# A change to a kernel

A Trainium2 kernel in raw Bass. Each change is traced through the code before it is run; then its result is given, and at the end why.

## The inputs

From the reference program:

~~~python
D_MODEL = 1024
BATCH = 1
SEQ = 256
DEPTH = 1
CONV_DIM = D_MODEL
CONV_WIDTH = 3
N_HEADS = 16
HEAD_DIM = 64
ATTN_DIM = N_HEADS * HEAD_DIM
MOBA_BLOCK = 256
TOP_BLOCKS = 3
Q_CHUNK = 32
ROPE_THETA = 10000.0
IN_PROJ_DIM = 3 * CONV_DIM + 3 * ATTN_DIM + 2 * D_MODEL
N_EXPERTS = 32
TOP_K = 4
D_FF = D_MODEL
SWIGLU_LIMIT = 7.0
SWIGLU_ALPHA = 1.702
MOE_BLOCK = 128
EPS = 1e-5
kernel_name = "hybrid_gated_conv_moba_moe_block"
_drawn_inputs = setup_inputs
def setup_inputs(seed: int = 0) -> dict:
    key = jax.random.key(seed)
    ks = jax.random.split(key, 16)
    f32 = jnp.float32
    nrm = lambda k, shape, fan_in: jax.random.normal(k, shape, f32) * (fan_in ** -0.5)
    return {
        "x": jax.random.normal(ks[0], (BATCH, SEQ, D_MODEL), f32),
        "norm_mix_g": 1.0 + 0.02 * jax.random.normal(ks[1], (D_MODEL,), f32),
        "w_in": nrm(ks[2], (D_MODEL, IN_PROJ_DIM), D_MODEL),
        "conv_w": nrm(ks[3], (CONV_WIDTH, CONV_DIM), CONV_WIDTH),
        "w_conv_out": nrm(ks[4], (CONV_DIM, D_MODEL), CONV_DIM),
        "w_attn_out": nrm(ks[5], (ATTN_DIM, D_MODEL), ATTN_DIM),
        "w_out": nrm(ks[6], (D_MODEL, D_MODEL), D_MODEL),
        "norm_ffn_g": 1.0 + 0.02 * jax.random.normal(ks[7], (D_MODEL,), f32),
        "router_w": nrm(ks[8], (D_MODEL, N_EXPERTS), D_MODEL),
        "router_b": 0.01 * jax.random.normal(ks[9], (N_EXPERTS,), f32),
        "w_gate_up": nrm(ks[10], (N_EXPERTS, D_MODEL, 2 * D_FF), D_MODEL),
        "b_gate_up": 0.02 * jax.random.normal(ks[11], (N_EXPERTS, 2 * D_FF), f32),
        "w_down": nrm(ks[12], (N_EXPERTS, D_FF, D_MODEL), D_FF),
        "b_down": 0.02 * jax.random.normal(ks[13], (N_EXPERTS, D_MODEL), f32),
        "norm_final_g": 1.0 + 0.02 * jax.random.normal(ks[14], (D_MODEL,), f32),
    }
def setup_inputs(seed=0):
    import zlib
    import numpy as np
    out = dict(_drawn_inputs(seed))
    spreads = {}
    factors = {'b_gate_up': 5.658, 'b_down': 6.434, 'norm_final_g': 2.879}
    for name, (base, spread) in spreads.items():
        noise = np.random.default_rng([zlib.crc32(name.encode()), seed]).standard_normal(out[name].shape)
        drawn = base * np.exp(spread * noise) if base else spread * noise
        out[name] = __import__('jax').numpy.asarray(drawn.astype(out[name].dtype))
    for name, factor in factors.items():
        out[name] = (out[name] * factor).astype(out[name].dtype)
    return out
~~~

## The kernel

This version passes the check below. Parts that the changes do not touch are left out, as marked.

~~~python
from contextlib import ExitStack
import numpy as np
import concourse.bass as bass
from concourse import mybir
F32 = mybir.dt.float32
F32R = mybir.dt.float32r
I32 = mybir.dt.int32
ALU = mybir.AluOpType
ACT = mybir.ActivationFunctionType
AX_X = mybir.AxisListType.X
P = 128
D = 1024
SEQ = 256
HEADS = 16
HEAD_DIM = 64
EXPERTS = 32
TOP_K = 4
D_FF = 1024
EPS = 1e-5
SWIGLU_LIMIT = 7.0
SWIGLU_ALPHA = 1.702
ROPE_THETA = 10000.0
SCALE = HEAD_DIM ** -0.5
KC = D // P
TT = SEQ // P
HALF = 512
PAIRS = HEADS // 2
COLS = 256
UNIT = KC * COLS
RING = 8
AHEAD = 2
SLOTS = 64
FIRST_SLOT = 0
PASSES = (FIRST_SLOT + SEQ + SLOTS - 1) // SLOTS
MASKED = -3.0e38
ROUTE_STEPS = 2
GROUPS = [("q", 3 * D), ("k", 4 * D), ("v", 5 * D), ("conv_c", D), ("conv_x", 2 * D), ("conv_b", 0),
          ("gate_conv", 6 * D), ("gate_attn", 7 * D)]
PER_GROUP = D // COLS
IN_UNITS = [(g, i, c0 + i * COLS) for g, c0 in GROUPS for i in range(PER_GROUP)]
OUT_UNITS = [(g, i, i * COLS) for g in ("conv_out", "attn_out", "w_out") for i in range(PER_GROUP)]
MIX_UNITS = IN_UNITS + OUT_UNITS
N_MIX = len(MIX_UNITS)
ATTN_FROM = 3 * PER_GROUP
GU_UNITS = KC
DOWN_UNITS = KC // 2
EXPERT_UNITS = GU_UNITS + DOWN_UNITS
LATE = 6
OWN = 3
PAD = -3.4e38
TAKEN = 3.4e38
BY_ACT = ("q", "k", "v", "conv_c", "gate_conv", "gate_attn")
TABLE = {}
_at = 0
for _name, _n in (("ident", P), ("before", P), ("ones", P), ("causal", P), ("cos", SEQ), ("sin", SEQ),
                  ("slot", 2 * SLOTS)):
    TABLE[_name] = (_at, _at + _n)
    _at += _n
TABLE_COLS = _at
def constants():
    t = np.zeros((P, TABLE_COLS), np.float32)
    def put(name, a):
        lo, hi = TABLE[name]
        t[:, lo:hi] = a
# ... lines 65 to 76 left out
def build(nc, x, table, norm_mix_g, w_in, conv_w, w_conv_out, w_attn_out, w_out, norm_ffn_g, router_w,
          router_b, w_gate_up, b_gate_up, w_down, b_down, norm_final_g, out):
    with ExitStack() as ctx:
        def sb(name, shape, dt=F32):
            return ctx.enter_context(nc.sbuf_tensor(name, shape, dt))
        def sem(name):
            return ctx.enter_context(nc.semaphore(name))
        ring = sb("ring", [P, RING, UNIT])
        with ExitStack() as mixing:
            def early(name, shape):
                return mixing.enter_context(nc.sbuf_tensor(name, shape, F32R))
# ... lines 88 to 93 left out
        ring_late = sb("ring_late", [P, LATE, UNIT])
        b_gu = sb("b_gu", [P, 2 * D_FF])
        b_dn = sb("b_dn", [P, D])
        g_fin = sb("g_fin", [P, D])
        tab = sb("tab", [P, TABLE_COLS])
        h_tok = sb("h_tok", [P, TT, D])
        n_tok = sb("n_tok", [P, TT, D])
        q_feat = sb("q_feat", [P, PAIRS, SEQ])
        area_a = sb("area_a", [P, 2 * KC * SEQ])
        area_b = sb("area_b", [P, KC * SEQ])
        area_c = sb("area_c", [P, KC, SEQ + 2])
        area_d = sb("area_d", [P, 4 * SEQ + 12 * P])
# ... lines 106 to 110 left out
        stat = sb("stat", [P, 8])
# ... lines 112 to 121 left out
        top0 = sb("top0", [P, TT])
        first = sb("first", [P, TT])
        chosen = sb("chosen", [P, TT, EXPERTS])
        weight = sb("weight", [P, TT, EXPERTS])
        weight_t = sb("weight_t", [P, SEQ])
        part_sum = sb("part_sum", [P, TT, PER_GROUP])
        slot_of = sb("slot_of", [P, TT, EXPERTS + 1])
        most = sb("most", [P, 1])
        most_i = sb("most_i", [P, 1], I32)
        def tb(name, lo=0, n=None):
            a, b = TABLE[name]
            return tab[:, a + lo:(b if n is None else a + lo + n)]
        k_feat = area_a[:, :].rearrange("p (j h s) -> p j h s", j=PAIRS, h=2)
# ... lines 135 to 143 left out
        square = area_b[:, 0:D]
        def part(area, at, n):
            return area[:, at:at + n]
        gate_sb = part(area_a, 0, HALF)
        up_sb = part(area_a, HALF, HALF)
        sig_sb = part(area_a, 2 * HALF, HALF)
        act_sb = part(area_a, 3 * HALF, HALF)
        y_sb = part(area_a, 4 * HALF, 2 * HALF).rearrange("p (n c) -> p n c", n=2)
        scat_sb = part(area_a, 6 * HALF, SEQ).rearrange("p (t c) -> p t c", t=TT)
        act_t = part(area_b, 0, HALF).rearrange("p (c s) -> p c s", c=4)
        xg_sb = part(area_b, HALF, HALF)
        xg_t = part(area_b, 2 * HALF, HALF).rearrange("p (c s) -> p c s", c=4)
        onehot = part(area_b, 3 * HALF, TT * SLOTS).rearrange("p (t s) -> p t s", t=TT)
        whot = part(area_b, 3 * HALF + TT * SLOTS, TT * P).rearrange("p (t s) -> p t s", t=TT)
        pick = part(area_b, 3 * HALF + TT * (SLOTS + P), SLOTS)
        ps = ctx.enter_context(nc.psum_tensor("ps", [P, 8, HALF], F32))
        GATE, UP, Y0, Y1 = 0, 1, 2, 3
        ACT_T, SCAT_T, XG, XG_T = GATE, UP, Y0, Y1
# ... lines 162 to 165 left out
        bias_in = sem("bias_in")
        slot_in = [sem(f"slot_in{i}") for i in range(RING)]
        unit_used = sem("unit_used")
# ... lines 169 to 171 left out
        lo_dve = sem("lo_dve")
        lo_pool = sem("lo_pool")
        full_ready = sem("full_ready")
        a_hi_ready = sem("a_hi_ready")
        a_lo_ready = sem("a_lo_ready")
        a_lo_dve = sem("a_lo_dve")
        b_hi_ready = sem("b_hi_ready")
        b_lo_ready = sem("b_lo_ready")
        own_in = [sem(f"own_in{i}") for i in range(OWN)]
        late_in = [sem(f"late_in{i}") for i in range(LATE)]
        zeroed = sem("zeroed")
        bias_zeroed = sem("bias_zeroed")
        ones_ready = sem("ones_ready")
        squared = sem("squared")
# ... lines 186 to 199 left out
        attn_taken = sem("attn_taken")
        routed = sem("routed")
        logit_step = sem("logit_step")
# ... lines 203 to 218 left out
        scat_flipped = sem("scat_flipped")
        scat_ready = sem("scat_ready")
        y0_ready = sem("y0_ready")
        y1_ready = sem("y1_ready")
        scattered = sem("scattered")
        summed = sem("summed")
        final_h = sem("final_h")
        weighted = sem("weighted")
        feat_ready_dve = sem("feat_ready_dve")
        final_ready = sem("final_ready")
        stored = sem("stored")
        block = ctx.enter_context(nc.Block())
        def wait_unit(eng, n):
            eng.wait_ge(slot_in[n % RING], 16 * (n // RING + 1))
        def place(it, u):
            if isinstance(it, int) and it == 0:
                if u in (0, 1, 10):
                    i = (0, 1, 10).index(u)
                    buf = (area_d[:, 0:UNIT], q_feat[:].rearrange("p c s -> p (c s)"),
                           area_c[:].rearrange("p c s -> p (c s)")[:, 0:UNIT])[i]
                    return buf, own_in[i], 16
                if u == 11:
                    return ring_late[:, 0, :], late_in[0], 16
                n = N_MIX + u - 2
                return ring[:, n % RING, :], slot_in[n % RING], 16 * (n // RING + 1)
            if u < LATE - 1:
                return ring_late[:, u + 1, :], late_in[u + 1], it * 16
            n = N_MIX + u - (LATE - 1)
            return ring[:, n % RING, :], slot_in[n % RING], (it + n // RING + 1) * 16
        def wait_expert_unit(eng, it, u):
            _, landed, value = place(it, u)
            eng.wait_ge(landed, value)
        def taken(n):
            by_act = MIX_UNITS[n][0] in BY_ACT
            count = sum((m[0] in BY_ACT) == by_act for m in MIX_UNITS[:n + 1])
            return (taken_act if by_act else taken_dve), count
        def expert_passes(eng, start, body, finish, begun=0):
            start(0)
            with eng.Fori(begun, EXPERTS) as e:
                body(0, e)
            finish(0)
            eng.wait_ge(route_step, ROUTE_STEPS)
            count = eng.value_load(most_i[0:1, 0:1], min_val=0, max_val=2 * SEQ)
            with eng.If(count > SLOTS):
                with eng.Fori(1, PASSES) as r:
                    start(r)
                    with eng.Fori(0, EXPERTS) as e:
                        body(r, e)
                    finish(r)
        def nothing(r):
            pass
        @block.sync
        def _(sp):
            mix_dram = {"conv_out": w_conv_out, "attn_out": w_attn_out, "w_out": w_out}
            def load_unit(n):
                name, _, c0 = MIX_UNITS[n]
                src = mix_dram.get(name, w_in)[:, c0:c0 + COLS].rearrange("(k p) n -> p k n", p=P)
                if n >= RING:
                    sp.wait_ge(lo_dve, n - RING + 1)
                    sp.wait_ge(lo_pool, n - RING + 1)
                sp.dma_start(ring[:, n % RING, :].rearrange("p (k n) -> p k n", k=KC), src).then_inc(
                    slot_in[n % RING], 16)
            for t in range(TT):
                sp.dma_start(h_tok[:, t, :], x[t * P:(t + 1) * P, :]).then_inc(x_in[t], 16)
            load_unit(0)
            sp.dma_start(tab[:], table).then_inc(table_in, 16)
            sp.dma_start(g_mix[:], norm_mix_g).then_inc(gain_in, 16)
            load_unit(1)
            sp.dma_start(taps[:], conv_w).then_inc(small_in, 16)
            sp.dma_start(r_w[:], router_w.rearrange("(k p) e -> p k e", p=P)).then_inc(small_in, 16)
            sp.dma_start(r_b[:], router_b).then_inc(small_in, 16)
            sp.dma_start(g_ffn[:], norm_ffn_g.partition_broadcast(P)).then_inc(small_in, 16)
            for n in range(2, N_MIX):
                load_unit(n)
            def load_expert_unit(it, e, u):
                buf, landed, _ = place(it, u)
                if u < GU_UNITS:
                    src = w_gate_up[bass.ds(e, 1), u * P:(u + 1) * P, :].rearrange("e p n -> (e p) n")
                else:
                    src = w_down[bass.ds(e, 1), :, :].rearrange(
                        "e (h c p) n -> c p (e h) n", h=2, c=DOWN_UNITS)[u - GU_UNITS]
                    buf = buf.rearrange("p (h n) -> p h n", h=2)
                sp.dma_start(buf, src).then_inc(landed, 16)
            def start(r):
                if not isinstance(r, int):
                    return
                for u in range(EXPERT_UNITS):
                    if u == 0:
                        sp.wait_ge(attn_taken, PAIRS)
                    elif u == 1:
                        sp.wait_ge(a_hi_ready, 5)
                        sp.wait_ge(a_lo_ready, 3)
                    elif u < 10:
                        sp.wait_ge(lo_dve, N_MIX + u - 2 - RING + 1)
                        sp.wait_ge(lo_pool, N_MIX + u - 2 - RING + 1)
                    elif u == 10:
                        sp.wait_ge(b_hi_ready, 8)
                        sp.wait_ge(b_lo_ready, 8)
                    else:
                        sp.wait_ge(unit_used, N_MIX)
                    load_expert_unit(0, 0, u)
                for u in range(EXPERT_UNITS):
                    if u >= LATE - 1:
                        sp.wait_ge(unit_used, N_MIX + u - (LATE - 1) + 2 + 1)
                    load_expert_unit(1, 1, u)
            def body(r, e):
                it = r * EXPERTS + e
                for u in range(EXPERT_UNITS):
                    sp.wait_ge(unit_used, it * EXPERT_UNITS + (N_MIX + u + 1 - EXPERT_UNITS))
                    load_expert_unit(it, e, u)
            expert_passes(sp, start, body, nothing, begun=2)
            for t in range(TT):
                sp.wait_ge(final_ready, t + 1)
                sp.dma_start(out[t * P:(t + 1) * P, :], n_tok[:, t, :]).then_inc(stored, 16)
            sp.wait_ge(stored, 16 * TT)
        @block.gpsimd
        def _(pool):
            def lo_half(n):
                pool.wait_ge(hi_done, n + 1)
                pool.tensor_tensor(w_lo[:, n % AHEAD, UNIT // 2:], ring[:, n % RING, UNIT // 2:],
                                   w_hi[:, n % AHEAD, UNIT // 2:].bitcast(F32), ALU.subtract).then_inc(lo_pool, 1)
            pool.memset(area_a[:], 0.0).then_inc(zeroed, 1)
            pool.memset(area_c[:, :, 0:2], 0.0).then_inc(zeroed, 1)
            pool.memset(weight_t[:], 0.0).then_inc(zeroed, 1)
            pool.memset(logit[:, :, EXPERTS:], PAD).then_inc(zeroed, 1)
            lo_half(0)
            for b in range(2):
                pool.wait_ge(a_hi_ready, b + 1)
                two = slice(2 * b, 2 * b + 2)
                pool.tensor_tensor(a_lo[:, two, :], n_feat[:, two, :], a_hi[:, two, :].bitcast(F32),
                                   ALU.subtract).then_inc(a_lo_ready, 1)
            lo_half(1)
            for n in range(N_MIX):
                name, i, _ = MIX_UNITS[n]
                if n == N_MIX - PER_GROUP:
                    pool.wait_ge(unit_used, n)
                    pool.memset(b_gu[:], 0.0).then_inc(bias_zeroed, 1)
                    pool.memset(b_dn[:], 0.0).then_inc(bias_zeroed, 1)
                    pool.wait_ge(bias_zeroed, 2)
                    pool.dma_start(b_gu[0:EXPERTS, :], b_gate_up).then_inc(bias_in, 16)
                    pool.dma_start(b_dn[0:EXPERTS, :], b_down).then_inc(bias_in, 16)
                    pool.dma_start(g_fin[:], norm_final_g.partition_broadcast(P)).then_inc(bias_in, 16)
                if n == N_MIX - 1:
                    pool.wait_ge(*taken(n - PER_GROUP))
                    pool.memset(y_sb[:, 0, :], 0.0).then_inc(y0_ready, 1)
                    pool.memset(y_sb[:, 1, :], 0.0).then_inc(y1_ready, 1)
                    pool.memset(scat_sb, 0.0).then_inc(scat_ready, 1)
                if n + AHEAD < N_MIX:
                    lo_half(n + AHEAD)
                if name == "conv_b":
                    pool.wait_ge(b_hi_ready, i + 1)
                    two = slice(2 * i, 2 * i + 2)
                    pool.tensor_tensor(b_lo[:, two, :], conv[:, two, :], b_hi[:, two, :].bitcast(F32),
                                       ALU.subtract).then_inc(b_lo_ready, 1)
                if n == len(IN_UNITS) - 1:
                    pool.wait_ge(a_hi_ready, 5)
                    pool.tensor_tensor(a_lo[:], q_feat[:], a_hi[:].bitcast(F32), ALU.subtract).then_inc(a_lo_ready, 1)
        @block.tensor
        def _(pe):
            def flip_norm():
                for c in range(KC):
                    for t in range(TT):
                        at = (c % 2) * SEQ + t * P
                        mm = pe.transpose(ps[:, 2 + c // 2, at:at + P], n_tok[:, t, c * P:(c + 1) * P], tb("ident"))
                mm.then_inc(flipped, 1)
# ... lines 384 to 407 left out
            def score(j):
                pe.wait_ge(roped, PER_GROUP + j // 2 + 1)
                if j >= 1:
                    pe.wait_ge(exp_done, j)
                pe.matmul(ps[:, 2, 0:SEQ].rearrange("p (h s) -> p h s", h=2), q_feat[:, j, 0:P],
                          k_feat[:, j, :, 0:P], start=True, stop=True)
                mm = pe.matmul(ps[:, 3, :].rearrange("p (h s) -> p h s", h=2), q_feat[:, j, P:SEQ],
                               k_feat[:, j, :, :], start=True, stop=True)
                mm.then_inc(scored, 1)
            def flip_prob(j):
                pe.wait_ge(prob_ready, j + 1)
                if j >= 1:
                    pe.wait_ge(prob_t_ready, j)
                for h in range(2):
                    for b in range(3):
                        mm = pe.transpose(ps[:, 4 + h, b * P:(b + 1) * P], prob[:, h, b * P:(b + 1) * P],
                                          tb("ident"))
                mm.then_inc(prob_flipped, 1)
# ... lines 426 to 466 left out
            mm.then_inc(routed, 1)
            pe.wait_ge(logit_step, 1)
            for t in range(TT):
                mm = pe.transpose(ps[:, 1, t * P:(t + 1) * P], logit_f[:, t * P:(t + 1) * P], tb("ident"))
# ... lines 471 to 473 left out
            for lo, first_op in ((1, "before"), (2, "ones")):
                pe.matmul(ps[:, 2, lo * EXPERTS:(lo + 1) * EXPERTS], tb("ones"), chosen[:, 0, :],
                          start=True, stop=False)
                mm = pe.matmul(ps[:, 2, lo * EXPERTS:(lo + 1) * EXPERTS], tb(first_op), chosen[:, 1, :],
                               start=False, stop=True)
            mm.then_inc(routed, 1)
            def start_result():
                pe.wait_ge(weighted, 1)
                for t in range(TT):
                    mm = pe.transpose(ps[0:EXPERTS, 0, t * P:(t + 1) * P], weight[:, t, :], tb("ident"))
                mm.then_inc(routed, 1)
                pe.wait_ge(bias_in, 16 * 3)
                pe.wait_ge(logit_step, 3)
                for t in range(TT):
                    for n in range(2):
                        mm = pe.matmul(ps[:, 4 + 2 * t + n, :], weight_t[:, t * P:(t + 1) * P],
                                       b_dn[:, n * HALF:(n + 1) * HALF], start=True, stop=True)
                mm.then_inc(scat_flipped, 1)
            def gather(g, busy):
                pe.wait_ge(onehot_ready, g)
                pe.wait_ge(y0_ready, busy)
                for t in range(TT):
                    for n in range(2):
                        mm = pe.matmul(ps[n * SLOTS:(n + 1) * SLOTS, XG, :], onehot[:, t, :],
                                       n_tok[:, t, n * HALF:(n + 1) * HALF], start=(t == 0), stop=(t == TT - 1),
                                       skip_group_check=True)
                mm.then_inc(gathered, 1)
            def flip_gathered(g, busy):
                pe.wait_ge(xg_ready, g)
                pe.wait_ge(y1_ready, busy)
                for c in range(4):
                    mm = pe.transpose(ps[:, XG_T, c * P:(c + 1) * P], xg_sb[:, c * P:(c + 1) * P], tb("ident"))
                mm.then_inc(xg_flipped, 1)
            def scatter(t, n, restart=False):
                return pe.matmul(ps[:, 4 + 2 * t + n, :], scat_sb[:, t, :], y_sb[:, n, :],
                                 start=restart, stop=True, skip_group_check=True)
            def start(r):
                g = r * (EXPERTS + 1) + 1
                gather(g, r * EXPERTS + 1)
                flip_gathered(g, r * EXPERTS + 1)
                if isinstance(r, int):
                    start_result()
                    body(0, 0)
                else:
                    for t in range(TT):
                        for n in range(2):
                            scatter(t, n, restart=True)
            def body(r, e):
                it = r * EXPERTS + e
                g = r * (EXPERTS + 1) + e + 1
                pe.wait_ge(pick_ready, g)
                pe.wait_ge(act_t_ready, it + 1)
                pe.wait_ge(scat_ready, it + 1)
                for b in range(2):
                    for h in range(2):
                        lo = b * D_FF + h * HALF
                        pe.matmul(ps[h * SLOTS:(h + 1) * SLOTS, GATE + b, :], pick, b_gu[:, lo:lo + HALF],
                                  start=True, stop=False, skip_group_check=True)
                pe.wait_ge(xg_t_ready, g)
                for k in range(GU_UNITS):
                    wait_expert_unit(pe, it, k)
                    for b in range(2):
                        for h in range(2):
                            lo = b * D_FF + h * HALF
                            mm = pe.matmul(ps[h * SLOTS:(h + 1) * SLOTS, GATE + b, :],
                                           xg_t[:, k % 4, (k // 4) * SLOTS:(k // 4 + 1) * SLOTS],
                                           place(it, k)[0][:, lo:lo + HALF],
                                           start=False, stop=(k == GU_UNITS - 1), skip_group_check=True)
                    mm.then_inc(unit_used, 1)
                    if k == 0:
                        scatter_waits(it + 1)
                        for t in range(TT):
                            for n in range(2):
                                scatter(t, n)
                gather(g + 1, it + 1)
                flip_gathered(g + 1, it + 1)
                pe.wait_ge(act_ready, it + 1)
                for c in range(4):
                    mm = pe.transpose(ps[:, ACT_T, c * P:(c + 1) * P], act_sb[:, c * P:(c + 1) * P], tb("ident"))
                mm.then_inc(act_flipped, 1)
                pe.wait_ge(whot_ready, it + 1)
                for t in range(TT):
                    mm = pe.transpose(ps[:, SCAT_T, t * P:(t + 1) * P], whot[:, t, :], tb("ident"))
                mm.then_inc(scat_flipped, 1)
                pe.wait_ge(act_t_ready, it + 2)
                pe.wait_ge(xg_t_ready, g + 1)
                for j in range(DOWN_UNITS):
                    wait_expert_unit(pe, it, GU_UNITS + j)
                    for n in range(2):
                        for h in range(2):
                            lo = h * D + n * HALF
                            mm = pe.matmul(ps[h * SLOTS:(h + 1) * SLOTS, Y0 + n, :],
                                           act_t[:, j, h * SLOTS:(h + 1) * SLOTS],
                                           place(it, GU_UNITS + j)[0][:, lo:lo + HALF],
                                           start=(j == 0), stop=(j == DOWN_UNITS - 1), skip_group_check=True)
                    mm.then_inc(unit_used, 1)
            def scatter_waits(n):
                pe.wait_ge(y0_ready, n)
                pe.wait_ge(y1_ready, n)
                pe.wait_ge(scat_ready, n)
            def finish(r):
                scatter_waits((r + 1) * EXPERTS + 1)
                for t in range(TT):
                    for n in range(2):
                        scatter(t, n).then_inc(scattered, 1)
            expert_passes(pe, start, body, finish, begun=1)
        @block.scalar
        def _(act):
            def load_root_table():
                act.wait_ge(ones_ready, 1)
                act.activation(spare[:, 1:2], spare[:, 0:1], ACT.Sqrt)
            def squares(t):
                act.activation(square, h_tok[:, t, :], ACT.Square,
                               accum_out=stat[:, t:t + 1]).then_inc(squared, 1)
            def hi(n):
                wait_unit(act, n)
                if n >= AHEAD:
                    act.wait_ge(unit_used, n - AHEAD + 1)
                act.copy(w_hi[:, n % AHEAD, :], ring[:, n % RING, :]).then_inc(hi_done, 1)
            def root(n):
                act.wait_ge(meaned, n)
                act.activation(stat[:, 4:4 + TT], stat[:, 2:2 + TT], ACT.Sqrt).then_inc(rooted, 1)
            def take(n):
                name, i, _ = MIX_UNITS[n]
                act.wait_ge(unit_used, n + 1)
                src = ps[:, n % 2, :].rearrange("p (m s) -> p m s", m=2)
                if name in ("q", "k"):
# ... lines 601 to 626 left out
            def take_prob_t(j):
                act.wait_ge(prob_flipped, j + 1)
                if j >= 1:
                    act.wait_ge(attended, j)
                act.copy(prob_t, ps[:, 4:6, 0:3 * P]).then_inc(prob_t_ready, 1)
# ... lines 632 to 640 left out
            for n in range(N_MIX):
# ... lines 642 to 657 left out
                if name == "w_out":
                    act.wait_ge(*taken(n))
                    for t in range(TT):
                        at = (i * TT + t) * COLS
                        act.activation(area_a[:, at:at + COLS], h_tok[:, t, i * COLS:(i + 1) * COLS], ACT.Square,
                                       accum_out=part_sum[:, t, i:i + 1]).then_inc(squared, 1)
                s = n - ATTN_FROM
                if 0 <= s < PAIRS:
# ... lines 666 to 672 left out
            act.wait_ge(routed, 1)
            act.activation(logit_f[:], ps[:, 0, 0:SEQ], ACT.Identity, bias=r_b[:, 0:1]).then_inc(logit_step, 1)
            act.wait_ge(route_step, 1)
            for t in range(TT):
                last = act.activation(weight[:, t, :], logit[:, t, 0:EXPERTS], ACT.Exp, bias=top0[:, t:t + 1])
            last.then_inc(logit_step, 1)
            def start(r):
                g = r * (EXPERTS + 1) + 1
                act.wait_ge(gathered, g)
                act.copy(xg_sb, ps[:, XG, :]).then_inc(xg_ready, 1)
                act.wait_ge(xg_flipped, g)
                act.copy(xg_t, ps[:, XG_T, :].rearrange("p (c s) -> p c s", c=4)).then_inc(xg_t_ready, 1)
                if isinstance(r, int):
                    act.wait_ge(routed, 4)
                    act.wait_ge(zeroed, 3)
                    act.copy(weight_t[0:EXPERTS, :], ps[0:EXPERTS, 0, 0:SEQ]).then_inc(logit_step, 1)
            def body(r, e):
                it = r * EXPERTS + e
                g = r * (EXPERTS + 1) + e + 1
                act.wait_ge(gate_ready, it + 1)
                act.activation(sig_sb, gate_sb, ACT.Sigmoid, scale=SWIGLU_ALPHA).then_inc(sig_ready, 1)
                act.wait_ge(gathered, g + 1)
                act.copy(xg_sb, ps[:, XG, :]).then_inc(xg_ready, 1)
                act.wait_ge(xg_flipped, g + 1)
                act.copy(xg_t, ps[:, XG_T, :].rearrange("p (c s) -> p c s", c=4)).then_inc(xg_t_ready, 1)
                act.wait_ge(act_flipped, it + 1)
                act.copy(act_t, ps[:, ACT_T, :].rearrange("p (c s) -> p c s", c=4)).then_inc(act_t_ready, 1)
                act.wait_ge(scat_flipped, it + 2)
                act.copy(scat_sb, ps[:, SCAT_T, 0:SEQ].rearrange("p (t s) -> p t s", t=TT)).then_inc(scat_ready, 1)
                act.wait_ge(unit_used, it * EXPERT_UNITS + (N_MIX + EXPERT_UNITS))
                act.copy(y_sb[:, 0, :], ps[:, Y0, :]).then_inc(y0_ready, 1)
            expert_passes(act, start, body, nothing)
            load_root_table()
            for t in range(TT):
                act.wait_ge(final_h, 1)
                act.activation(n_tok[:, t, :], h_tok[:, t, :], ACT.Square,
                               accum_out=stat[:, t:t + 1]).then_inc(squared, 1)
            root(3)
        @block.vector
        def _(dve):
            done = [0]
            def link(ins):
                done[0] += 1
                ins.then_inc(dve_done, 1)
                dve.wait_ge(dve_done, done[0])
            def mean(src):
                dve.tensor_scalar(stat[:, 2:2 + TT], src, 1.0 / D, EPS, ALU.mult, ALU.add).then_inc(meaned, 1)
            def lo_half(n):
                dve.wait_ge(hi_done, n + 1)
                dve.tensor_tensor(w_lo[:, n % AHEAD, 0:UNIT // 2], ring[:, n % RING, 0:UNIT // 2],
                                  w_hi[:, n % AHEAD, 0:UNIT // 2].bitcast(F32), ALU.subtract).then_inc(lo_dve, 1)
            def inv_root(n):
                dve.wait_ge(rooted, n)
                link(dve.reciprocal(stat[:, 6:6 + TT], stat[:, 4:4 + TT]))
            def pairs(n):
                return ps[:, n % 2, :].rearrange("p (m s) -> p m s", m=2)
            def rope(n):
# ... lines 730 to 734 left out
                if name == "q":
                    dve.tensor_tensor(q_feat[:, 2 * i:2 * i + 2, :], z_raw, z_swap, ALU.add).then_inc(roped, 1)
                else:
                    for h in range(2):
# ... lines 739 to 788 left out
            def normalise(j):
                dve.wait_ge(exp_done, j + 1)
                link(dve.reciprocal(row_inv[:], row_sum[:]))
                for q in range(2):
                    for h in range(2):
                        i = 2 * q + h
                        lo, hi = (0, P) if q == 0 else (P, 3 * P)
                        last = dve.tensor_scalar(prob[:, h, lo:hi], prob[:, h, lo:hi], row_inv[:, i:i + 1], None,
                                                 ALU.mult)
                last.then_inc(prob_ready, 1)
            def take_attn(j):
                dve.wait_ge(attended, j + 1)
                dve.tensor_copy(q_feat[:, j, :], ps[:, 6, 0:SEQ]).then_inc(attn_taken, 1)
# ... lines 802 to 872 left out
            link(last)
            dve.tensor_scalar(chosen[:], left[:, :, 0:EXPERTS], TAKEN, None, ALU.is_equal).then_inc(route_step, 1)
            dve.wait_ge(routed, 3)
            before = ps[:, 2, 0:TT * EXPERTS].rearrange("p (t e) -> p t e", t=TT)
# ... lines 877 to 879 left out
            link(dve.tensor_reduce(most[:], ps[:, 2, TT * EXPERTS:(TT + 1) * EXPERTS], AX_X, ALU.max))
            dve.tensor_scalar(most_i[:], most[:], float(FIRST_SLOT), None, ALU.add).then_inc(route_step, 1)
            dve.wait_ge(route_step, ROUTE_STEPS)
            def weigh():
                shape = [P, TT, EXPERTS]
                dve.wait_ge(logit_step, 2)
                link(dve.tensor_tensor(weight[:], weight[:], chosen[:], ALU.mult))
                link(dve.tensor_reduce(top[:], weight[:], AX_X, ALU.add))
                link(dve.reciprocal(first[:], top[:]))
                dve.tensor_tensor(weight[:], weight[:], first[:].unsqueeze(2).to_broadcast(shape),
                                  ALU.mult).then_inc(weighted, 1)
                dve.wait_ge(weighted, 1)
            def next_tokens(e):
                for t in range(TT):
                    last = dve.tensor_scalar(onehot[:, t, :], tb("slot", 0, SLOTS), slot_of[:, t, bass.ds(e, 1)],
                                             None, ALU.is_equal)
                last.then_inc(onehot_ready, 1)
            def pick_bias(e):
                dve.tensor_copy(pick, tab[:, bass.ds(e + TABLE["ident"][0], 1)].to_broadcast([P, SLOTS])).then_inc(
                    pick_ready, 1)
            def start(r):
                if not isinstance(r, int):
                    dve.wait_ge(gathered, r * (EXPERTS + 1))
                    dve.wait_ge(scattered, r * (2 * TT))
                    dve.memset(scat_sb, 0.0)
                    dve.tensor_scalar(slot_of[:], slot_of[:], -float(SLOTS), None, ALU.add).then_inc(route_step, 1)
                    dve.wait_ge(route_step, r + ROUTE_STEPS)
                next_tokens(0)
                pick_bias(0)
                if isinstance(r, int):
                    weigh()
            def body(r, e):
                it = r * EXPERTS + e
                g = r * (EXPERTS + 1) + e + 1
                dve.wait_ge(gathered, g)
                next_tokens(e + 1)
                dve.wait_ge(scat_flipped, it + 1)
                for t in range(TT):
                    last = dve.tensor_scalar(whot[:, t, :], tb("slot"), slot_of[:, t, bass.ds(e, 1)],
                                             weight[:, t, bass.ds(e, 1)], ALU.is_equal, ALU.mult)
                last.then_inc(whot_ready, 1)
                dve.wait_ge(unit_used, it * EXPERT_UNITS + (N_MIX + GU_UNITS))
                dve.tensor_scalar(gate_sb, ps[:, GATE, :], SWIGLU_LIMIT, None, ALU.min).then_inc(gate_ready, 1)
                dve.tensor_scalar(up_sb, ps[:, UP, :], SWIGLU_LIMIT, -SWIGLU_LIMIT, ALU.min, ALU.max).then_inc(
                    up_ready, 1)
                pick_bias(e + 1)
                dve.wait_ge(gate_ready, it + 1)
                dve.wait_ge(up_ready, it * 2 + 1)
                dve.scalar_tensor_tensor(out=up_sb, in0=up_sb, scalar=1.0, in1=gate_sb, op0=ALU.add,
                                         op1=ALU.mult).then_inc(up_ready, 1)
                dve.wait_ge(up_ready, it * 2 + 2)
                dve.wait_ge(sig_ready, it + 1)
                dve.tensor_tensor(act_sb, up_sb, sig_sb, ALU.mult).then_inc(act_ready, 1)
                dve.wait_ge(unit_used, it * EXPERT_UNITS + (N_MIX + EXPERT_UNITS))
                dve.tensor_copy(y_sb[:, 1, :], ps[:, Y1, :]).then_inc(y1_ready, 1)
            def finish(r):
                for t in range(TT):
                    for n in range(2):
                        cols = slice(n * HALF, (n + 1) * HALF)
                        dve.wait_ge(scattered, r * (2 * TT) + (2 * t + n + 1))
                        dve.tensor_tensor(h_tok[:, t, cols], h_tok[:, t, cols], ps[:, 4 + 2 * t + n, :],
                                          ALU.add).then_inc(summed, 1)
                dve.wait_ge(summed, (r + 1) * (2 * TT))
            expert_passes(dve, start, body, finish)
            dve.memset(stat[:, 2:3], 0.0).then_inc(final_h, 1)
            dve.wait_ge(squared, 1 + TT * PER_GROUP + TT)
            mean(stat[:, 0:TT])
            inv_root(3)
            for t in range(TT):
                dve.scalar_tensor_tensor(out=n_tok[:, t, :], in0=h_tok[:, t, :], scalar=stat[:, 6 + t:7 + t],
                                         in1=g_fin[:], op0=ALU.mult, op1=ALU.mult).then_inc(final_ready, 1)
def kernel(**inputs):
    import concourse.bacc as bacc
    from concourse.bass_utils import run_bass_kernel_spmd
    a = {n: np.ascontiguousarray(v) for n, v in inputs.items()}
    arrays = {
        "x": a["x"].reshape(SEQ, D),
        "table": constants(),
        "norm_mix_g": np.ascontiguousarray(a["norm_mix_g"].reshape(KC, P).T),
        "w_in": a["w_in"],
        "conv_w": np.ascontiguousarray(a["conv_w"].reshape(3, KC, P).transpose(2, 1, 0)),
        "w_conv_out": a["w_conv_out"],
        "w_attn_out": a["w_attn_out"],
        "w_out": a["w_out"],
        "norm_ffn_g": a["norm_ffn_g"],
        "router_w": a["router_w"],
        "router_b": np.pad(a["router_b"].reshape(EXPERTS, 1), ((0, P - EXPERTS), (0, 0))),
        "w_gate_up": a["w_gate_up"],
        "b_gate_up": a["b_gate_up"],
        "w_down": a["w_down"],
        "b_down": a["b_down"],
        "norm_final_g": a["norm_final_g"],
    }
    nc = bacc.Bacc("TRN2", target_bir_lowering=False, num_devices=1)
    args = [nc.dram_tensor(f"in_{n}", v.shape, mybir.dt.from_np(v.dtype), kind="ExternalInput").ap()
            for n, v in arrays.items()]
    args.append(nc.dram_tensor("out_hidden", (SEQ, D), F32, kind="ExternalOutput").ap())
    build(nc, *args)
    r = run_bass_kernel_spmd(nc, [{f"in_{n}": v for n, v in arrays.items()}], core_ids=[0])
    return r.results[0]["out_hidden"].reshape(1, SEQ, D)
~~~

## The check

Each version is built for the chip and then run in the instruction-level simulator with its race detector on. The run must end, and the outputs must be finite and agree with the reference within bounds. A version can fail by a data race, a semaphore race, a deadlock, NaN or inf, wrong values, a read of memory that it has not written, or a refusal by the build. The simulator fills memory that was never written with NaN and refuses most reads of bytes that still belong to an earlier tile.

## Change 1, to the kernel above

~~~diff
--- before.py
+++ after.py
@@ -47,6 +47,7 @@
 EXPERT_UNITS = GU_UNITS + DOWN_UNITS
 LATE = 6
 OWN = 3
+FIRST_EXPERTS = 3
 PAD = -3.4e38
 TAKEN = 3.4e38
 BY_ACT = ("q", "k", "v", "conv_c", "gate_conv", "gate_attn")
@@ -125,6 +126,7 @@
         weight = sb("weight", [P, TT, EXPERTS])
         weight_t = sb("weight_t", [P, SEQ])
         part_sum = sb("part_sum", [P, TT, PER_GROUP])
+        half_sum = sb("half_sum", [P, TT, 2])
         slot_of = sb("slot_of", [P, TT, EXPERTS + 1])
         most = sb("most", [P, 1])
         most_i = sb("most_i", [P, 1], I32)
@@ -150,6 +152,7 @@
         act_sb = part(area_a, 3 * HALF, HALF)
         y_sb = part(area_a, 4 * HALF, 2 * HALF).rearrange("p (n c) -> p n c", n=2)
         scat_sb = part(area_a, 6 * HALF, SEQ).rearrange("p (t c) -> p t c", t=TT)
+        final = part(area_a, 0, TT * D).rearrange("p (t c) -> p t c", t=TT)
         act_t = part(area_b, 0, HALF).rearrange("p (c s) -> p c s", c=4)
         xg_sb = part(area_b, HALF, HALF)
         xg_t = part(area_b, 2 * HALF, HALF).rearrange("p (c s) -> p c s", c=4)
@@ -222,7 +225,10 @@
         y1_ready = sem("y1_ready")
         scattered = sem("scattered")
         summed = sem("summed")
-        final_h = sem("final_h")
+        final_squared = sem("final_squared")
+        final_meaned = sem("final_meaned")
+        final_rooted = sem("final_rooted")
+        final_step = sem("final_step")
         weighted = sem("weighted")
         feat_ready_dve = sem("feat_ready_dve")
         final_ready = sem("final_ready")
@@ -230,21 +236,25 @@
         block = ctx.enter_context(nc.Block())
         def wait_unit(eng, n):
             eng.wait_ge(slot_in[n % RING], 16 * (n // RING + 1))
+        own = (area_d[:, 0:UNIT], q_feat[:].rearrange("p c s -> p (c s)"),
+               area_c[:].rearrange("p c s -> p (c s)")[:, 0:UNIT])
+        def ring_place(n):
+            return ring[:, n % RING, :], slot_in[n % RING], 16 * (n // RING + 1)
+        def own_place(i, loads):
+            return own[i], own_in[i], 16 * loads
+        def late_place(i, loads):
+            return ring_late[:, i, :], late_in[i], 16 * loads
+        BUFFERS = RING + OWN + LATE
+        FIRST_PLACES = ([ring_place(N_MIX + i) for i in range(RING)] + [own_place(i, 1) for i in range(OWN)]
+                        + [late_place(i, 1) for i in range(LATE)]
+                        + [ring_place(N_MIX + RING + i) for i in range(RING)]
+                        + [own_place(i, 2) for i in range(OWN)] + [late_place(i, 2) for i in range(LATE)]
+                        + [ring_place(N_MIX + 2 * RING + i) for i in range(RING)])[:FIRST_EXPERTS * EXPERT_UNITS]
         def place(it, u):
-            if isinstance(it, int) and it == 0:
-                if u in (0, 1, 10):
-                    i = (0, 1, 10).index(u)
-                    buf = (area_d[:, 0:UNIT], q_feat[:].rearrange("p c s -> p (c s)"),
-                           area_c[:].rearrange("p c s -> p (c s)")[:, 0:UNIT])[i]
-                    return buf, own_in[i], 16
-                if u == 11:
-                    return ring_late[:, 0, :], late_in[0], 16
-                n = N_MIX + u - 2
-                return ring[:, n % RING, :], slot_in[n % RING], 16 * (n // RING + 1)
-            if u < LATE - 1:
-                return ring_late[:, u + 1, :], late_in[u + 1], it * 16
-            n = N_MIX + u - (LATE - 1)
-            return ring[:, n % RING, :], slot_in[n % RING], (it + n // RING + 1) * 16
+            if isinstance(it, int) and it < FIRST_EXPERTS:
+                return FIRST_PLACES[it * EXPERT_UNITS + u]
+            buf, landed, value = FIRST_PLACES[(FIRST_EXPERTS - 1) * EXPERT_UNITS + u]
+            return buf, landed, it * 16 + (value - 16 * (FIRST_EXPERTS - 1))
         def wait_expert_unit(eng, it, u):
             _, landed, value = place(it, u)
             eng.wait_ge(landed, value)
@@ -252,7 +262,7 @@
             by_act = MIX_UNITS[n][0] in BY_ACT
             count = sum((m[0] in BY_ACT) == by_act for m in MIX_UNITS[:n + 1])
             return (taken_act if by_act else taken_dve), count
-        def expert_passes(eng, start, body, finish, begun=0):
+        def expert_passes(eng, start, body, finish, begun=0, end=None):
             start(0)
             with eng.Fori(begun, EXPERTS) as e:
                 body(0, e)
@@ -265,8 +275,8 @@
                     with eng.Fori(0, EXPERTS) as e:
                         body(r, e)
                     finish(r)
-        def nothing(r):
-            pass
+                if end is not None:
+                    end()
         @block.sync
         def _(sp):
             mix_dram = {"conv_out": w_conv_out, "attn_out": w_attn_out, "w_out": w_out}
@@ -302,35 +312,40 @@
             def start(r):
                 if not isinstance(r, int):
                     return
-                for u in range(EXPERT_UNITS):
-                    if u == 0:
-                        sp.wait_ge(attn_taken, PAIRS)
-                    elif u == 1:
-                        sp.wait_ge(a_hi_ready, 5)
-                        sp.wait_ge(a_lo_ready, 3)
-                    elif u < 10:
-                        sp.wait_ge(lo_dve, N_MIX + u - 2 - RING + 1)
-                        sp.wait_ge(lo_pool, N_MIX + u - 2 - RING + 1)
-                    elif u == 10:
-                        sp.wait_ge(b_hi_ready, 8)
-                        sp.wait_ge(b_lo_ready, 8)
-                    else:
-                        sp.wait_ge(unit_used, N_MIX)
-                    load_expert_unit(0, 0, u)
-                for u in range(EXPERT_UNITS):
-                    if u >= LATE - 1:
-                        sp.wait_ge(unit_used, N_MIX + u - (LATE - 1) + 2 + 1)
-                    load_expert_unit(1, 1, u)
+                def load_first(i):
+                    load_expert_unit(i // EXPERT_UNITS, i // EXPERT_UNITS, i % EXPERT_UNITS)
+                sp.wait_ge(attn_taken, PAIRS)
+                load_first(RING)
+                sp.wait_ge(a_hi_ready, 5)
+                sp.wait_ge(a_lo_ready, 3)
+                load_first(RING + 1)
+                for i in range(RING):
+                    sp.wait_ge(lo_dve, N_MIX + i - RING + 1)
+                    sp.wait_ge(lo_pool, N_MIX + i - RING + 1)
+                    load_first(i)
+                sp.wait_ge(b_hi_ready, 8)
+                sp.wait_ge(b_lo_ready, 8)
+                load_first(RING + 2)
+                sp.wait_ge(unit_used, N_MIX)
+                for i in range(RING + OWN, FIRST_EXPERTS * EXPERT_UNITS):
+                    if i >= BUFFERS:
+                        sp.wait_ge(unit_used, N_MIX + i - BUFFERS + 1)
+                    load_first(i)
             def body(r, e):
                 it = r * EXPERTS + e
                 for u in range(EXPERT_UNITS):
                     sp.wait_ge(unit_used, it * EXPERT_UNITS + (N_MIX + u + 1 - EXPERT_UNITS))
                     load_expert_unit(it, e, u)
-            expert_passes(sp, start, body, nothing, begun=2)
-            for t in range(TT):
-                sp.wait_ge(final_ready, t + 1)
-                sp.dma_start(out[t * P:(t + 1) * P, :], n_tok[:, t, :]).then_inc(stored, 16)
-            sp.wait_ge(stored, 16 * TT)
+            def finish(r):
+                for q in range(2 * TT):
+                    t, n = q // 2, q % 2
+                    cols = slice(n * HALF, (n + 1) * HALF)
+                    sp.wait_ge(final_ready, r * (2 * TT) + (q + 1))
+                    sp.dma_start(out[t * P:(t + 1) * P, cols], final[:, t, cols]).then_inc(stored, 16)
+            def end():
+                sp.wait_ge(stored, PASSES * 2 * TT * 16)
+            expert_passes(sp, start, body, finish, begun=FIRST_EXPERTS, end=end)
+            sp.wait_ge(stored, 2 * TT * 16)
         @block.gpsimd
         def _(pool):
             def lo_half(n):
@@ -477,18 +492,20 @@
                 mm = pe.matmul(ps[:, 2, lo * EXPERTS:(lo + 1) * EXPERTS], tb(first_op), chosen[:, 1, :],
                                start=False, stop=True)
             mm.then_inc(routed, 1)
-            def start_result():
+            def flip_weights():
                 pe.wait_ge(weighted, 1)
                 for t in range(TT):
-                    mm = pe.transpose(ps[0:EXPERTS, 0, t * P:(t + 1) * P], weight[:, t, :], tb("ident"))
+                    mm = pe.transpose(ps[0:EXPERTS, XG, t * P:(t + 1) * P], weight[:, t, :], tb("ident"))
+                    if t == 0:
+                        mm.then_inc(scat_flipped, 1)
                 mm.then_inc(routed, 1)
+            def start_result():
                 pe.wait_ge(bias_in, 16 * 3)
                 pe.wait_ge(logit_step, 3)
                 for t in range(TT):
                     for n in range(2):
-                        mm = pe.matmul(ps[:, 4 + 2 * t + n, :], weight_t[:, t * P:(t + 1) * P],
-                                       b_dn[:, n * HALF:(n + 1) * HALF], start=True, stop=True)
-                mm.then_inc(scat_flipped, 1)
+                        pe.matmul(ps[:, 4 + 2 * t + n, :], weight_t[:, t * P:(t + 1) * P],
+                                  b_dn[:, n * HALF:(n + 1) * HALF], start=True, stop=True)
             def gather(g, busy):
                 pe.wait_ge(onehot_ready, g)
                 pe.wait_ge(y0_ready, busy)
@@ -512,8 +529,8 @@
                 gather(g, r * EXPERTS + 1)
                 flip_gathered(g, r * EXPERTS + 1)
                 if isinstance(r, int):
-                    start_result()
-                    body(0, 0)
+                    for e in range(FIRST_EXPERTS - 1):
+                        body(0, e)
                 else:
                     for t in range(TT):
                         for n in range(2):
@@ -540,11 +557,16 @@
                                            place(it, k)[0][:, lo:lo + HALF],
                                            start=False, stop=(k == GU_UNITS - 1), skip_group_check=True)
                     mm.then_inc(unit_used, 1)
-                    if k == 0:
+                    if isinstance(it, int) and it == 0:
+                        if k == 0:
+                            flip_weights()
+                    elif k == 0:
                         scatter_waits(it + 1)
                         for t in range(TT):
                             for n in range(2):
                                 scatter(t, n)
+                if isinstance(it, int) and it == 0:
+                    start_result()
                 gather(g + 1, it + 1)
                 flip_gathered(g + 1, it + 1)
                 pe.wait_ge(act_ready, it + 1)
@@ -576,7 +598,7 @@
                 for t in range(TT):
                     for n in range(2):
                         scatter(t, n).then_inc(scattered, 1)
-            expert_passes(pe, start, body, finish, begun=1)
+            expert_passes(pe, start, body, finish, begun=FIRST_EXPERTS - 1)
         @block.scalar
         def _(act):
             def load_root_table():
@@ -685,7 +707,7 @@
                 if isinstance(r, int):
                     act.wait_ge(routed, 4)
                     act.wait_ge(zeroed, 3)
-                    act.copy(weight_t[0:EXPERTS, :], ps[0:EXPERTS, 0, 0:SEQ]).then_inc(logit_step, 1)
+                    act.copy(weight_t[0:EXPERTS, :], ps[0:EXPERTS, XG, 0:SEQ]).then_inc(logit_step, 1)
             def body(r, e):
                 it = r * EXPERTS + e
                 g = r * (EXPERTS + 1) + e + 1
@@ -701,13 +723,16 @@
                 act.copy(scat_sb, ps[:, SCAT_T, 0:SEQ].rearrange("p (t s) -> p t s", t=TT)).then_inc(scat_ready, 1)
                 act.wait_ge(unit_used, it * EXPERT_UNITS + (N_MIX + EXPERT_UNITS))
                 act.copy(y_sb[:, 0, :], ps[:, Y0, :]).then_inc(y0_ready, 1)
-            expert_passes(act, start, body, nothing)
-            load_root_table()
-            for t in range(TT):
-                act.wait_ge(final_h, 1)
-                act.activation(n_tok[:, t, :], h_tok[:, t, :], ACT.Square,
-                               accum_out=stat[:, t:t + 1]).then_inc(squared, 1)
-            root(3)
+            def finish(r):
+                load_root_table()
+                for t in range(TT):
+                    for n in range(2):
+                        act.wait_ge(summed, r * (2 * TT) + (2 * t + n + 1))
+                        act.activation(xg_sb, h_tok[:, t, n * HALF:(n + 1) * HALF], ACT.Square,
+                                       accum_out=half_sum[:, t, n:n + 1]).then_inc(final_squared, 1)
+                    act.wait_ge(final_meaned, r * TT + (t + 1))
+                    act.activation(stat[:, 4 + t:5 + t], stat[:, 2 + t:3 + t], ACT.Sqrt).then_inc(final_rooted, 1)
+            expert_passes(act, start, body, finish)
         @block.vector
         def _(dve):
             done = [0]
@@ -900,6 +925,7 @@
             def start(r):
                 if not isinstance(r, int):
                     dve.wait_ge(gathered, r * (EXPERTS + 1))
+                    dve.wait_ge(stored, r * (2 * TT * 16))
                     dve.wait_ge(scattered, r * (2 * TT))
                     dve.memset(scat_sb, 0.0)
                     dve.tensor_scalar(slot_of[:], slot_of[:], -float(SLOTS), None, ALU.add).then_inc(route_step, 1)
@@ -933,21 +959,35 @@
                 dve.wait_ge(unit_used, it * EXPERT_UNITS + (N_MIX + EXPERT_UNITS))
                 dve.tensor_copy(y_sb[:, 1, :], ps[:, Y1, :]).then_inc(y1_ready, 1)
             def finish(r):
-                for t in range(TT):
+                def add(t):
                     for n in range(2):
                         cols = slice(n * HALF, (n + 1) * HALF)
                         dve.wait_ge(scattered, r * (2 * TT) + (2 * t + n + 1))
                         dve.tensor_tensor(h_tok[:, t, cols], h_tok[:, t, cols], ps[:, 4 + 2 * t + n, :],
                                           ALU.add).then_inc(summed, 1)
+                def final_mean(t):
+                    dve.wait_ge(final_squared, r * (2 * TT) + 2 * (t + 1))
+                    dve.tensor_tensor(stat[:, t:t + 1], half_sum[:, t, 0:1], half_sum[:, t, 1:2],
+                                      ALU.add).then_inc(final_step, 1)
+                    dve.wait_ge(final_step, r * (2 * TT) + (2 * t + 1))
+                    dve.tensor_scalar(stat[:, 2 + t:3 + t], stat[:, t:t + 1], 1.0 / D, EPS, ALU.mult,
+                                      ALU.add).then_inc(final_meaned, 1)
+                def final_norm(t):
+                    dve.wait_ge(final_rooted, r * TT + (t + 1))
+                    dve.reciprocal(stat[:, 6 + t:7 + t], stat[:, 4 + t:5 + t]).then_inc(final_step, 1)
+                    dve.wait_ge(final_step, r * (2 * TT) + (2 * t + 2))
+                    for n in range(2):
+                        cols = slice(n * HALF, (n + 1) * HALF)
+                        dve.scalar_tensor_tensor(out=final[:, t, cols], in0=h_tok[:, t, cols],
+                                                 scalar=stat[:, 6 + t:7 + t], in1=g_fin[:, cols], op0=ALU.mult,
+                                                 op1=ALU.mult).then_inc(final_ready, 1)
+                for t in range(TT):
+                    add(t)
                 dve.wait_ge(summed, (r + 1) * (2 * TT))
+                for t in range(TT):
+                    final_mean(t)
+                    final_norm(t)
             expert_passes(dve, start, body, finish)
-            dve.memset(stat[:, 2:3], 0.0).then_inc(final_h, 1)
-            dve.wait_ge(squared, 1 + TT * PER_GROUP + TT)
-            mean(stat[:, 0:TT])
-            inv_root(3)
-            for t in range(TT):
-                dve.scalar_tensor_tensor(out=n_tok[:, t, :], in0=h_tok[:, t, :], scalar=stat[:, 6 + t:7 + t],
-                                         in1=g_fin[:], op0=ALU.mult, op1=ALU.mult).then_inc(final_ready, 1)
 def kernel(**inputs):
     import concourse.bacc as bacc
     from concourse.bass_utils import run_bass_kernel_spmd
~~~

### Trace

1. The diff in order.
 - `FIRST_EXPERTS = 3`; new tensor `half_sum` [P, 2, 2]; new view `final` = `area_a` columns 0..2047.
 - Semaphore `final_h` goes; `final_squared`, `final_meaned`, `final_rooted`, `final_step` come.
 - `place` becomes a table over 8 ring, 3 own and 6 late buffers. `expert_passes` gains `end`.
 - sync: new first loads, `finish` storing half rows, `stored` totals.
 - tensor: `flip_weights` uses bank XG (2) inside `body(0, 0)`; `start_result` moves behind the gate/up loop of `body(0, 0)`; `start` runs two bodies, `begun=2`.
 - scalar: `weight_t` copied from XG; `finish` squares into `xg_sb`.
 - vector: `start` waits on `stored`; `finish` does add, mean, norm.

2. Buffer table. N_MIX = 32 + 12 = 44. Indices 0..7 are ring n=44..51; 8..10 own; 11..16 late; 17..24 ring n=52..59; 25..27 own; 28..33 late; 34, 35 ring n=60, 61. Expert 2 uses indices 24..35: slot 3, own 0..2, late 0..5, slots 4 and 5, twelve distinct buffers. Slot 3 at n=59 waits 16*(59//8+1) = 128. Its loads are n=3, 11, 19, 27, 35, 43, 51, 59, eight of them, so 128 agrees. At it=3 the formula gives 48 + (128 - 32) = 144, the ninth load. Own 0 at it=3 gives 48 + 0 = 48, the third load. Slot 4 at n=60: loads 4, 12, 20, 28, 36, 44, 52, 60, also 128. At it=31, slot 3 gives 496 + 96 = 592 = 37 loads, that is 8 + 29. The counts hold.

3. Are buffers overwritten early? Index 17 waits `unit_used` 44+17-17+1 = 45, index 0 consumed. Index 25 waits 53, index 8 consumed. Index 35 waits 63, index 18 consumed. In the loop, it=3, u=0 waits 36+44+1-12 = 69, index 24 consumed (44+25). The first own loads keep the waits `attn_taken`, `a_hi_ready`/`a_lo_ready`, and `b_hi_ready`/`b_lo_ready`; ring loads i=0 and i=7 wait `lo_dve` and `lo_pool` at 37 and 44. Late buffers wait `unit_used` 44, as late slots did before. The tensor engine reaches 68 in its two unrolled bodies, so sync's largest start wait, 63, is reachable.

4. Are the own buffers large enough? `area_d` has 4*256+12*128 = 2560 columns, `q_feat` 2048, `area_c` 8*258 = 2064; UNIT is 2048. The gate/up rows need 2048 and the down rearrangement 2*1024. They fit.

5. Bank XG for weights. `flip_weights` writes `ps[0:EXPERTS, XG, ...]`. The earlier reader of bank 2 is the scalar copy to `xg_sb`; `flip_gathered` waited `xg_ready` 1. The next writer is `gather(2, 1)`, behind `start_result`, which waits `logit_step` 3, incremented by the copy out of XG. Bank 0 is filling with gate sums then and is not touched. The move is ordered.

6. Counts around it. `scat_flipped` gets one from the t=0 transpose and one later in the body: vector waits 1, scalar waits 2. `routed` reaches 4 from the t=1 transpose. Can scalar, held in `start` on `routed` 4, block the tensor engine? Before `flip_weights` the tensor engine needs `pick_ready` 1, `xg_t_ready` 1, `scat_ready` 1 and `act_t_ready` 1. The first is vector's, the second precedes the `routed` wait, the third is pool's. The initial `act_t_ready` increment lies in left-out lines, and no printed part of either `start` supplies it; the old `body(0, 0)` needed it too. No cycle shows.

7. Now the moved `start_result`. Formerly `start` ran `start_result()`, containing `pe.wait_ge(bias_in, 16 * 3)`, and then `body(0, 0)`. Now `body(0, 0)` is entered directly and `start_result()` is called after the k loop. The first matmuls of the body are `pe.matmul(ps[...GATE + b, :], pick, b_gu[:, lo:lo + HALF], start=True, ...)`. Who writes `b_gu`? Pool: `pool.memset(b_gu[:], 0.0)`, then `pool.dma_start(b_gu[0:EXPERTS, :], b_gate_up).then_inc(bias_in, 16)`.

8. Does another wait cover that DMA? Before the read the tensor engine waits `onehot_ready`, `y0_ready` 1, `xg_ready`, `y1_ready` 1, `pick_ready`, `act_t_ready`, `scat_ready`. The pool-sourced ones are increments of memsets issued after the DMA at n=43. A memset finishing shows that pool issued the DMA at n=40, not that its bytes landed; the Trainium skill's DMA page names the full completion semaphore as the ordering available. The DMA increments only `bias_in`. The only printed wait on `bias_in` is the one in `start_result`, now behind the four bias matmuls and the eight gate/up units. The tensor queue also has left-out mixing and router lines; nothing printed there waits on it.

9. So the `b_gu` DMA write and the tensor read for expert 0 have no order. In time the DMA may well land earlier, since routing lies between, but a race detector works on order. Expert 1's read follows the wait and is safe. `b_dn` is read after it. `g_fin` is read by vector after `scattered`, which follows it on the tensor queue.

10. The final stage. `final` covers `gate_sb`, `up_sb`, `sig_sb`, `act_sb`. Their last foreign readers are Sigmoid (`sig_ready` waited) and the `act_sb` transposes, ahead of the matmuls that raise `scattered`. `xg_sb` was last read by transposes behind `xg_flipped`, waited by scalar. Pass 0: `summed` 1..4, `final_squared` 2 then 4, `final_step` 1, 2, 3, 4, `final_meaned` 1, 2, `final_rooted` 1, 2, `final_ready` 1..4. Each wait has its increment and no engine waits backwards.

11. Stores. Four DMAs give `stored` 64, and sync waits 2*2*16 = 64. In a further pass vector waits 64r before rewriting `gate_sb`, which also orders the repeated writes to `out`; `end` waits 4*64 = 256 inside the `If`. Only full totals are awaited, so the shared semaphore is sound.

12. Weighing. The table, banks, counts and final stage close. What remains is the `b_gu` read ahead of `pe.wait_ge(bias_in, 16 * 3)`, unordered on every schedule as far as the printed lines show. It is met at the first expert, before any value could be judged. The forecast is a data race on `b_gu`; the remaining doubt is a wait in left-out lines.

Verdict before the run: it fails with a data race (chance of passing: 10 in 100).

### Result

The version failed with a data race.

~~~text
RaceCondition: Single-core race (core 0)
READ(b_gu) without proper synchronization with prior op WRITE(b_gu) that updates bias_in to 16, but this READ only waited on bias_in >= 0. The prior op is SDMA packets on SWDGE queue 0 (qPoolDynamic) engines 0,1,2,3,4,5,6,7,8,9,10,11,12,13,14,15 (#0 on engine 0).
Prior Instruction I-624 :  PL DMACopy wait:S[bias_zeroed]>=2 out=[dt.float32@b_gu_set:[[2048, 32], [1, 2048]]] in=[dt.float32@in_b_gate_up_set:[[2048, 32], [1, 2048]]] queue=qPoolDynamic mode=Copy oob_is_err=True cce_op=AluOpType.bypass single_packet=False ant_dge_precooked=False  update:S[bias_in]+=16
Current Instruction I-3101 :  PE Matmult wait:S[scat_ready]>=1 out=[dt.float32@ps_set:[[4096, 64], [1, 512]]] in=[dt.float32@b_gu_set:[[2048, 128], [1, 512]], dt.float32@area_b_set+1920:[[2048, 128], [1, 64]]] start_tensor_calc=True stop_tensor_calc=False tile_size=(128, 64) tile_position=(0, 0) 
~~~

## Trying a fix

Steps 7 to 9 found this fault: the PE Matmult I-3101 reads `b_gu` having waited on bias_in >= 0, against Pool's DMA I-624 that updates bias_in to 16. A repair can put the wait for 48 ahead of the first bias matmul.

~~~diff
--- before.py
+++ after.py
@@ -501,5 +501,4 @@
                 mm.then_inc(routed, 1)
             def start_result():
-                pe.wait_ge(bias_in, 16 * 3)
                 pe.wait_ge(logit_step, 3)
                 for t in range(TT):
@@ -530,4 +529,5 @@
                 flip_gathered(g, r * EXPERTS + 1)
                 if isinstance(r, int):
+                    pe.wait_ge(bias_in, 16 * 3)
                     for e in range(FIRST_EXPERTS - 1):
                         body(0, e)
~~~

The tensor engine now waits for all three bias loads before `body(0, 0)`, so the reads of `b_gu` and, later in queue order, `b_dn` follow them. The loads depend on `unit_used` 40 and `bias_zeroed` 2, both reached without this wait, so no cycle arises and no count changes. `start_result` stays behind the gate/up loop. The remaining risk is a fault in the new final stage or buffer reuse that the first race hid; the printed counts there agree. Chance of passing: 87 in 100.

The patched version failed with a data race.

~~~text
RaceCondition: Single-core race (core 0)
WRITE(area_b) without proper synchronization with prior op WRITE(area_b) which is Activation instruction #367, but this WRITE is only synchronized with Activation instructions through #365.
Prior Instruction I-3971 : ACT Activation wait:S[summed]>=1 out=[dt.float32@area_b_set+512:[[2048, 128], [1, 512]], dt.float32@half_sum_set:[[4, 128], [1, 1]]] in=[dt.float32@h_tok_set:[[2048, 128], [1, 512]], 0, 1, 0] func=ActivationFunctionType.Square  update:S[final_squared]++1
Current Instruction I-3973 : ACT Activation wait:S[summed]>=2 out=[dt.float32@area_b_set+512:[[2048, 128], [1, 512]], dt.float32@half_sum_set+1:[[4, 128], [1, 1]]] in=[dt.float32@h_tok_set+512:[[2048, 128], [1, 512]], 0, 1, 0] func=ActivationFunctionType.Square  update:S[final_squared]++1
~~~

### A second try, on top of the first

The first fault is gone: this run reports no race on `b_gu`, and a second fault that the first one hid now shows. In the scalar engine's new `finish`, all four Square activations write the same `xg_sb`, columns 512 to 1023 of `area_b`. I-3971, for n=0, raises `final_squared` to 1, but I-3973, for n=1, waits only for `summed` 2. Vector raises that after `scattered` and has not waited on `final_squared` by then. The second WRITE is thus synchronized through Activation #365 and not #367. The t=1 squares repeat the slip within their row. A repair can order every Square behind the one before. A wait on its own `final_squared` increment does so; separate outputs would need other parts of `area_b` with writers of their own.

~~~diff
--- before.py
+++ after.py
@@ -731,4 +731,5 @@
                         act.activation(xg_sb, h_tok[:, t, n * HALF:(n + 1) * HALF], ACT.Square,
                                        accum_out=half_sum[:, t, n:n + 1]).then_inc(final_squared, 1)
+                        act.wait_ge(final_squared, r * (2 * TT) + (2 * t + n + 1))
                     act.wait_ge(final_meaned, r * TT + (t + 1))
                     act.activation(stat[:, 4 + t:5 + t], stat[:, 2 + t:3 + t], ACT.Sqrt).then_inc(final_rooted, 1)
~~~

Each Square now completes before the next one writes `xg_sb`. The waits ask for 1, 2, 3, 4 in pass 0 and four more per pass, each equal to the increments already issued by the scalar queue, so none waits on a later event. Vector still waits for 2 and 4. A next pass reaches `xg_sb` behind `gathered`, which follows vector's `final_squared` waits. The remaining risk is another race further on in the final stage; its other writes are disjoint or waited for. Chance of passing: 87 in 100.

The patched version passed the check.

The run bears out both waits together: no race is reported on `b_gu` or on the squares in `xg_sb`. No run tested the second wait alone, and the patched version was not run on a chip. The patch cures both faults, and gives up starting expert 0's bias and gate/up matmuls before the bias loads land. The second wait protects no output: nothing reads the squares in `xg_sb`, and each Square has its own column of `half_sum`. It only meets the check's rule on two writes. "would need other parts of `area_b`" is wrong: the halves of `final` in `area_a` would also serve.

## Why change 1 failed

A transfer has landed only once its full completion increment has arrived, as the Trainium skill's DMA page states. Before the change `start_result()` ran ahead of `body(0, 0)`, and its wait protected the bias reads.

A chip is exposed too. If the DMA were late, expert 0 would take the memset's zeros or part of the rows as its bias. That is not run, and routing work in between makes it unlikely in time.

The second rule is the check's: two ScalarE writes of the same SBUF bytes need a wait for the first one's completion, directly or through another engine, or an explicit drain between them, also when both stand on one queue and nobody reads the bytes. The tensor engine's accumulating matmuls of one row tile into one PSUM bank pass without such waits. Before the change, the final squares wrote a different row of `n_tok` for each `t`.

The trace in hindsight. The forecast was right about the first fault. Steps 7 and 8 decided it: the only printed wait on `bias_in` had moved behind the first `b_gu` read, and the pool memsets issued later prove issue, not landing. Step 8 left room for an unseen wait, which the first message settles.

Step 10 missed the second fault. It followed `xg_sb` to its last readers and checked the counts, but did not ask what orders one Square's write behind the previous one. Step 12 was therefore wrong to say that the final stage closes. The pass of the patched version supports the buffer table, bank XG and the store counts of steps 2 to 6 and 11 in the simulator, for the passes that its routing ran. Step 6 still rests on left-out lines for the first `act_t_ready` increment.

To carry over. When a helper that contains a semaphore wait is moved later on an engine's queue, list every read that the wait had covered, including reads outside the helper such as `b_gu` here, and check that each still follows a wait for the DMA's full completion count. When an engine such as ScalarE writes a scratch area of SBUF several times, check also that each write is ordered behind the completion of the one before, by its own wait, an explicit drain or through another engine.
